# A change to a kernel

A Trainium2 kernel in raw Bass. Each change is traced through the code before it is run; then its result is given, and at the end why.

## The inputs

From the reference program:

~~~python
D_MODEL = 1024
BATCH = 1
SEQ = 1024
DEPTH = 1
GDN_HEADS = 4
GDN_HEAD_DIM = 128
GDN_WIDTH = GDN_HEADS * GDN_HEAD_DIM
GDN_CONV = 4
GDN_CHUNK = 64
DIL_HEADS = 8
DIL_HEAD_DIM = 64
DIL_WIDTH = DIL_HEADS * DIL_HEAD_DIM
DIL_PATTERNS = ((128, 1), (512, 4), (2048, 16))
BAND_BLOCK = 128
MIX_WIDTH = GDN_WIDTH + DIL_WIDTH
IN_COLS = 3 * GDN_WIDTH + GDN_WIDTH + 2 * GDN_HEADS + 3 * DIL_WIDTH
D_FF = 2816
FFN_CONV = 3
EPS = 1e-6
D_MIX = D_MODEL
D_A = D_MIX // 2
D_B = D_MIX - D_A
CHUNK = 128
H_A = 4
HD_A = D_A // H_A
H_B = 4
HD_B = D_B // H_B
CONV_W = 31
D_FF_2 = 4 * D_MODEL
IN_COLS_2 = 2 * D_A + 2 * D_B
_drawn_inputs = setup_inputs
def setup_inputs(seed=0):
    out = dict(first_inputs(seed))
    for name, value in second_inputs(seed + 1).items():
        if name != "x":
            out[name + "_2"] = value
    return out
def setup_inputs(seed=0):
    import zlib
    import numpy as np
    out = dict(_drawn_inputs(seed))
    spreads = {}
    factors = {'norm1_w': 3.159,
     'gdn_norm_w': 5.619,
     'norm2_w': 3.696,
     'sgu_ln_g_2': 4.012,
     'sgu_ln_b_2': 8.0,
     'conv_b_2': 3.793,
     'conv_ln_g_2': 2.751,
     'conv_ln_b_2': 7.267}
    for name, (base, spread) in spreads.items():
        noise = np.random.default_rng([zlib.crc32(name.encode()), seed]).standard_normal(out[name].shape)
        drawn = base * np.exp(spread * noise) if base else spread * noise
        out[name] = __import__('jax').numpy.asarray(drawn.astype(out[name].dtype))
    for name, factor in factors.items():
        out[name] = (out[name] * factor).astype(out[name].dtype)
    return out
~~~

## The kernel

This version passes the check below. Parts that the changes do not touch are left out, as marked.

~~~python
from contextlib import ExitStack
import numpy as np
import concourse.bass as bass
from concourse import mybir
F32 = mybir.dt.float32
F32R = mybir.dt.float32r
ACT = mybir.ActivationFunctionType
ALU = mybir.AluOpType
AX_X = mybir.AxisListType.X
P = 128
D = 1024
S = 1024
KT = D // P
TT = S // P
HALF = 512
EPS = 1e-6
GH = 4
AH = 8
FF1 = 2816 // P
FF2 = 4096 // P
LEVELS = 7
TAPS31 = 31
LN0 = 3
CUT31 = 384
U_QKVB, U_QKV, U_Z, U_OUT1 = 0, 12, 24, 28
U_DENSE = U_OUT1 + 2 * (KT + 3 * FF1 + 16 + KT + 2 * FF2)
# ... lines 27 to 30 left out
C_SG, C_SB = 109, 113
T_EQ, T_IK, T_BP, T_G, T_NGC, T_NGAM, T_GE, T_KE, T_N = 0, 4, 8, 12, 16, 20, 24, 28, 32
def first(ap, n):
    return ap.unsqueeze(2).broadcast_to([ap.shape[0], ap.shape[1], n])
def again(ap, n):
    return ap.unsqueeze(1).broadcast_to([ap.shape[0], n, ap.shape[1]])
SIGNALS = {
# ... lines 38 to 47 left out
FREES = {"out": "x_done", "group": "x_done", "gate": "u_evac", "up": "u_evac", "v": "v_gelu", "u": "u_gelu", "sig": "g_sig",
# ... lines 49 to 51 left out
VECTOR_US = {"prep": 1.28, "high": 0, "unit": 0.45, "cdiag": 0.8, "diag": 0.8, "cols": 0.15, "cvar": 0.15, "mean": 0.15, "var": 0.15,
             "inv": 0.15, "fcols": 0.15, "finv": 0.15, "fturn": 1.25, "spread": 0, "sq": 0, "turn": 0, "dev": 0, "sig": 0,
             "v": 0, "silu": 0, "ffn2": 0, "fin2": 0, "mhi": 0}
UNIT_US, GROUP_US, PASS_US = 5.44, 1.36, 0.66
EVACUATES = ("out", "group", "gate", "up", "val", "u")
class Dense:
    def __init__(self, kept=()):
        self.kept = kept
        self.order, self.total, self.counts = [], {}, {}
        self.tile, self.bank, self.act = {}, {}, {}
        self.singles, self.groups, self.shared = [], [], []
        self.at, self.matmul_us, self.vector_us = U_OUT1, 0.0, 0.0
        self.norms, self.gating, self.convs, self.taps = [], [], [], ([], [])
        self.block_one()
        self.block_two()
        assert self.at == U_DENSE and not (self.norms or self.gating or self.convs or any(self.taps))
# ... lines 68 to 83 left out
    def count(self, signal, *stage):
        return self.counts[signal, stage]
    def prep(self, k):
        if k < U_DENSE:
            self.put("high" if k in self.kept else "prep", k)
    def split_before(self, k):
        return k - sum(1 for m in self.kept if m < k)
    def background(self, until):
        for chain in (self.norms, self.gating, self.convs):
            while chain and chain[0] != "|" and self.vector_us + VECTOR_US.get(chain[0][0], PASS_US) <= until:
                self.put(*chain.pop(0))
            if chain and chain[0] == "|":
                chain.pop(0)
        while any(self.taps) and self.vector_us + PASS_US <= until:
            self.tap()
    def tap(self):
        even, odd = self.taps
        ahead = even and (self.lead < TAPS31 // 2 or not odd)
        self.lead += 1 if ahead else -1
        _, a, q, i = stage = (even if ahead else odd).pop(0)
        self.put(*stage)
        if i == 0:
            self.convs += ["|"] + self.conv_norm(a, q)
    def drain(self):
        while self.norms or self.gating or self.convs or any(self.taps):
            self.background(1e9)
    def finish(self, chain):
        while chain:
            item = chain.pop(0)
            if item != "|":
                self.put(*item)
    def single(self, stage, late=()):
        self.prep(self.at + 3)
        for item in late:
            self.put(*item)
        self.matmul_us = max(self.matmul_us, self.vector_us - UNIT_US) + UNIT_US
        self.background(self.matmul_us)
        n = len(self.singles)
        self.tile[stage], self.bank[stage] = self.at, (n % 3, self.singles[n - 3] if n >= 3 else None)
        self.singles.append(stage)
        self.at += 1
        self.put(*stage)
# ... lines 126 to 146 left out
    def square(self, r, k):
        return ([("acc", r, k - 2)] if k >= 3 else []) + [("sq", r, k)]
    def factor(self, r):
        return ["|", ("cols", r), "|", ("diag", r), "|", ("spread", r)]
    def halves(self, r):
        items = []
        for k in range(0, KT, 2):
            items += [("ax", r, k), ("ax", r, k + 1), ("al", r, k), ("al", r, k + 1)]
        return items
    def in_place(self, r):
        items = []
        for k in range(KT):
            items += [("fx", r, k)] + self.square(r + 1, k)
        return items + [("acc", r + 1, KT - 2), ("acc", r + 1, KT - 1)]
    def conv_norm(self, a, q):
        return [("cmean", a, q), "|", ("cvar", a, q), "|", ("cdiag", a, q), "|", ("cnorm", a, q), "|", ("clow", a, q)]
    def out(self, w, a, r, late=()):
        for n in range(KT):
            self.single(("out", w, a, n), late)
            late = self.square(r, n)
        return late + [("acc", r, KT - 2), ("acc", r, KT - 1)]
    def ffn1(self, a, p, late=()):
        for j in (2 * p, 2 * p + 1):
            self.single(("gate", a, j), late)
            self.put("two", a, j)
            self.single(("up", a, j), [("silu", a, j)])
            self.put("two", a, j + FF1)
            self.act[1, a, j] = len(self.act)
            late = [("fin", a, j), ("low", 1, a, j)]
        return late
    def ffn2(self, a, p, late=()):
        for j in (2 * p, 2 * p + 1):
            self.single(("ffn2", a, j), late)
            self.act[2, a, j] = len(self.act)
            late = [("fin2", a, j), ("low", 2, a, j)]
        return late
# ... lines 183 to 256 left out
def tiles_of(dense, a):
    units = {}
    for stage, k in dense.tile.items():
        if stage[0] in ("gate", "up") and stage[1] == a:
            units[stage[0], stage[2]] = k
        elif stage[:3] == ("down", 1, a):
            units["down", 2 * stage[3]], units["down", 2 * stage[3] + 1] = k, k + 1
    return units
class Mixers:
    TILES = (4, 7, 0, 3), (5, 6, 1, 2)
    BUSY = {"gc": 0.5, "kk": 0.5, "cor": 0.36, "join": 0.6, "cor6": 0.3, "join6": 0.3, "qk": 0.5, "kT": 0.5, "vT": 0.5,
# ... lines 268 to 272 left out
    ON = {"pe": "gc kk cor join qk kT vT kS u o SU ot vt sc tr pv".split(),
          "dve": "D LT U T AT v qd r St ov orec on og lo ttr mx dg blo".split(),
          "act": "gam E half cp6 ke uc sq osd oh vb exp pt bhi".split()}
    def __init__(self):
        self.needs = {}
        for c in range(TT):
            self.recurrence(c)
            self.attention(c)
        self.place()
    @staticmethod
    def steps(c):
        return [(0, 0), (0, 1), (1, 0), (1, 1), (2, 0), (3, 0)]
    @staticmethod
    def last_of(j):
        return 1 if j < 2 else 0
    @staticmethod
    def keys(c, j, m):
        n = P * (Mixers.TILES[c % 2][j] + 1)
        return m * HALF, min(n, (m + 1) * HALF), n
    def put(self, *stage, after=()):
        self.needs[stage] = [w for w in after if w[1] >= 0]
# ... lines 294 to 371 left out
    def busy(self, stage):
        if stage in self.BUSY:
            return self.BUSY[stage]
        return self.BUSY[{("cor", 6): "cor6", ("join", 6): "join6"}.get((stage[0], stage[-1]), stage[0])]
    LATE = {"pe": 0.3, "dve": 0.12, "act": 0.12}
    NEAR = 0.25
    def place(self):
        engine = {name: e for e, names in self.ON.items() for name in names}
        after = {stage: [] for stage in self.needs}
# ... lines 381 to 417 left out
    def bias(self, stage):
        return 0.0
    def in_order(self, after, missing):
        done, todo = [], [stage for stage, n in missing.items() if not n]
        while todo:
            stage = todo.pop()
            done.append(stage)
            for w in after[stage]:
                missing[w] -= 1
                if not missing[w]:
                    todo.append(w)
        return done
def program(nc, a, out):
    ctx = ExitStack()
    with ctx:
        def dram(name, shape):
            return nc.dram_tensor(name, shape, F32, kind="Internal").ap()
        x_s, qkvz_s, qkvb_s = dram("x_s", [P, KT, S]), dram("qkvz_s", [P, 16, S]), dram("qkvb_s", [P, 12, S])
        wl_s = dram("wl_s", [P, 3 * FF1, D])
        def sb(name, shape, dt=F32, where=ctx):
            return where.enter_context(nc.sbuf_tensor(name, shape, dt))
        def sem(name):
            return ctx.enter_context(nc.semaphore(name))
        PS = ctx.enter_context(nc.psum_tensor("PS", [P, 8, HALF], F32))
        def acc(s):
            return PS[:, 2 * s:2 * s + 2, :].rearrange("p a b -> p (a b)")
        def heads(bank):
            return PS[:, bank, :].rearrange("p (h t) -> p h t", h=4)
        corner = PS[:, 0, 0:256].rearrange("p (h t) -> p h t", h=GH)
        inverse = PS[:, 1, :].rearrange("p (n h t) -> p n h t", n=2, h=GH)
        par = sb("par", [P, 512])
        ident = sb("ident", [P, P])
        triu = sb("triu", [P, P])
        ones = sb("ones", [P, P])
        small = sb("small", [P, 256])
        bah, bal, baw = sb("bah", [P, 8, 8], F32R), sb("bal", [P, 8, 8], F32R), sb("baw", [P, 8, 8])
        tab = sb("tab", [P, TT, T_N])
        raw = sb("raw", [P, 2, D])
        wh, wl = sb("wh", [P, 4, D], F32R), sb("wl", [P, 4, D], F32R)
        hh, hl = sb("hh", [P, KT, S], F32R), sb("hl", [P, KT, S], F32R)
        with ExitStack() as z:
            strip, lmask = sb("strip", [P, S], where=z), sb("lmask", [P, LEVELS - 1, 64], where=z)
            neg, identc = sb("neg", [P, P], where=z), sb("identc", [P, 64], where=z)
            ch = sb("ch", [P, 2, 16, P], where=z)
            qkvb = sb("qkvb", [P, 2, 3, S], where=z)
            vb = sb("vb", [P, 2, TT, P], where=z)
            G = {n: sb(n, [P, GH, P], where=z) for n in "E gam LT AT v ke qd u St on og TTf".split()}
# ... lines 465 to 477 left out
            st = sb("st", [P, 4, S], where=z)
            cacc = sb("cacc", [P, 2, S], where=z)
            sqb = sb("sqb", [P, S], where=z)
# ... lines 481 to 498 left out
        def whs(slot):
            return wh[:, slot]
        def wls(slot):
            return wl[:, slot]
        def normed(k):
            return (hf if k // 2 % 2 == 0 else sqt)[:, k % 2]
        def span(a):
            return slice(a * HALF, a * HALF + HALF)
        def half_of(r):
            return 1 if r in (N_B, F_B, F_B + 1, N_B2, O_B) else 0
        def sums(r):
            return vg[:, 0] if r in (N_A, N_A2) else nacc[:]
        def squares(r, k):
            if r in (N_A, N_A2):
                return vg[:, 1 + k % 2]
            return vt[:, 2] if k % 2 == 0 else sq[:]
        def blocks(ap):
            return ap.rearrange("p (t n) -> p t n", n=P)
        def column(c):
            return par[:, c:c + 1]
        def x_ready(r, k):
            if r in (N_A, N_B):
                return count("x_done", "out", 1, r - N_A, k)
            if r in (N_A2, N_B2):
                return count("x_done", "out", 2, half_of(r), k)
            if r in (F_A, F_B):
                return count("x_done", "group", 1, half_of(r), FF1 // 2 - 1, k)
            if r in (O_A, O_B):
                return count("x_done", "group", 2, half_of(r), FF2 // 2 - 1, k)
            return count("x_done", "fx", r - 1, k)
        def readers_done(r):
            return 1 + unit_of[{N_A: ("out", 1, 0, KT - 1), N_B: ("out", 1, 1, KT - 1), F_A + 1: ("up", 0, FF1 - 1),
                                F_B + 1: ("up", 1, FF1 - 1), N_A2: ("out", 2, 0, KT - 1), N_B2: ("out", 2, 1, KT - 1)}[r]]
        def slot_free(f):
            fn, a, j = list(dense.act)[f]
            return unit_of["down", fn, a, j // 2] + 2
        def out_tile(t):
            return (vg if t < 2 else vt)[:, 2 * (t % 2):2 * (t % 2) + 2, :].rearrange("p a n -> p (a n)")
        def sent_before(k):
            return sum(1 for m in sent if m < k and m % 4 == k % 4)
        def final_bank(a, t):
            return 6 if a == 0 else (6, 0, 2, 4)[t]
        names = """const_loaded rows_loaded pack_loaded par_mm par_ready consts_set xt_mm x_written x_spilled w_hi w_lo
            w_used n_sq n_v n_sd n_diag n_R n_x n_hi n_lo n_lo_odd v_chain tap0 conv silu sq_init
            col_mm ba_loaded ba_hi ba_lo ba_mm ba_copied st_written phase_end tab_dve tab_act tab_mm tables_loaded
            gc_mm d_ready gam_ready e_ready kk_mm lt_ready i_ready lev_l lev_u lev_w lev_t tf_ready tx_ready
            qk_mm at_ready kT_mm ke_ready vT_mm v_ready qd_ready ks_mm r_ready u_mm u_ready o_mm su_mm s_ready
            o_sq o_v o_sd o_r on_ready ot_mm og_ready oh_ready ol_ready
            vt_mm vb_ready s_mm s_max s_neg s_exp dg_ready p_mm p_evac pv_mm b_hi b_lo
            x_done u_evac f_one f_two f_silu a_f a_hi a_lo r_relu d_mm q_sq q_acc q_cols q_v q_sd q_diag q_spread q_R
            h_x h_hi h_lo v_gelu v_turned v_copied v_neg v_ssq v_n m_mm m_b g_sig g_ready c_tap c_sum
            c_cen c_sq c_n c_silu u_gelu u_mul fin_mm fin_evac
            sg_mm gate_set halo sgu_loaded final_loaded""".split()
# ... lines 552 to 558 left out
        def end_phase(eng, n):
            eng.drain().then_inc(s["phase_end"], 1)
            eng.wait_ge(s["phase_end"], 5 * n)
        w_in, w_out, w_up, w_down = a["w_in"][0], a["w_out"][0], a["w_up"][0], a["w_down"][0]
        w_in2, w_out2, w_ff1, w_ff2 = a["w_in_2"][0], a["w_out_2"][0], a["w_ff1_2"][0], a["w_ff2_2"][0]
        def cols(w, c):
            return w.rearrange("(k p) n -> p k n", p=P)[:, :, bass.ds(c, P)]
        def rows(w, r):
            return w[bass.ds(r, P), :]
        mixers = Mixers()
        def step(c, j, m):
            return 6 * c + (2 * j + m if j < 2 else 2 + j)
        def soft(j):
            return sm[:] if j % 2 == 0 else raw[:]
# ... lines 573 to 579 left out
        def _(sp):
            def load(k, src, m=0, i=0, down=False):
                if k >= 2:
                    sp.wait_ge(s["w_lo"], k - 1 + m * i)
                dst = raw[:, k % 2] if down else raw[:, k % 2].rearrange("p (k n) -> p k n", k=KT)
                sp.dma_start(dst, src).then_inc(w_loaded[k % 2], 16)
# ... lines 586 to 601 left out
            ff = a["ffn_conv_w"][0].rearrange("a (r p) -> (a r) p", p=P)
            sp.dma_start(pack[0:88, 1], ff[0:88, :]).then_inc(s["pack_loaded"], 16)
            sp.dma_start(pack[0:44, 2], ff[88:132, :]).then_inc(s["pack_loaded"], 16)
            sp.dma_start(pack[0:124, 3], a["conv_w_2"][0].rearrange("a (r p) -> (a r) p", p=P)).then_inc(s["pack_loaded"], 16)
            for dst, src in ((small[:, 0:4], a["dt_bias"][0]), (small[:, 4:8], a["a_log"][0])):
                sp.dma_start(dst, src.partition_broadcast(P)).then_inc(s["rows_loaded"], 16)
            sp.dma_start(baw[:], w_in.rearrange("(k p) n -> p k n", p=P)[:, :, 2048:2056]).then_inc(s["ba_loaded"], 16)
            for n in range(12):
                load(U_QKVB + n, cols(w_in, 2056 + P * n))
            with sp.Fori(0, 3) as i:
                for u in range(4):
                    load(U_QKV + u, cols(w_in, (4 * i + u) * P), 4, i)
            for n in range(4):
                load(U_Z + n, cols(w_in, 1536 + P * n))
            for n in range(2):
                load(U_OUT1 + n, cols(w_out, P * n))
            end_phase(sp, 1)
            def chunk(c):
                if c >= 2:
                    sp.wait_ge(s["og_ready"], c - 1)
                sp.dma_start(ch[:, c % 2], qkvz_s[:, :, c * P:(c + 1) * P]).then_inc(ch_loaded[c % 2], 16)
            def pair(i):
                if i >= 2:
                    sp.wait_ge(s["s_mm"], 12 * (i - 1))
                sp.dma_start(qkvb[:, i % 2], qkvb_s.rearrange("p (m t) s -> p m t s", m=3)[:, :, i, :]).then_inc(pair_loaded[i % 2], 16)
# ... lines 627 to 647 left out
            def load(k, src, down=False):
                if k - 2 in kept:
                    sp.wait_ge(s["w_hi"], k - 1)
                else:
                    sp.wait_ge(s["w_lo"], dense.split_before(k - 1))
                dst = raw[:, k % 2] if down else raw[:, k % 2].rearrange("p (k n) -> p k n", k=KT)
                sp.dma_start(dst, src).then_inc(w_loaded[k % 2], 16)
                back(k - 1)
            def back(k):
                if k in kept:
                    sp.wait_ge(s["w_used"], k - 3)
                    if sent_before(k):
                        sp.wait_ge(st_free[k % 4], 112 + 16 * sent_before(k))
                    sp.dma_start(wl[:, k % 4].bitcast(F32), wl_s[:, kept[k]]).then_inc(tile_moved[k % 4], 16)
# ... lines 662 to 688 left out
        def _(pool):
            def norm_halves(q):
                for k in range(1, KT, 2):
                    pool.wait_ge(s["n_hi"], KT * q + k + 1)
                    nc.gpsimd.tensor_tensor(hl[:, k], normed(k), hh[:, k].bitcast(F32), ALU.subtract).then_inc(s["n_lo_odd"], 1)
            nc.gpsimd.memset(ones[:], 1.0).then_inc(s["consts_set"], 1)
            pool.wait_ge(s["const_loaded"], 32)
            pool.wait_ge(s["x_written"], KT)
            pool.dma_start(x_s, x[:]).then_inc(s["x_spilled"], 16)
            norm_halves(0)
            for n in range(12):
                pool.wait_ge(s["st_written"], n + 1)
                pool.dma_start(qkvb_s[:, n], st[:, n % 4]).then_inc(st_free[n % 4], 16)
            with pool.Fori(0, 3) as i:
                for u in range(4):
                    pool.wait_ge(s["st_written"], 13 + u + 4 * i)
                    pool.dma_start(qkvz_s[:, bass.ds(4 * i + u, 1), :], st[:, u:u + 1]).then_inc(st_free[u], 16)
            for n in range(4):
                pool.wait_ge(s["st_written"], U_Z + n + 1)
                pool.dma_start(qkvz_s[:, 12 + n], st[:, n]).then_inc(st_free[n], 16)
            for b in range(4):
                pool.wait_ge(st_free[b], 16 * 7)
            pool.wait_ge(s["x_spilled"], 16)
            end_phase(pool, 1)
            nc.gpsimd.memset(G["TTf"][:], 0.0).then_inc(s["consts_set"], 1)
# ... lines 714 to 717 left out
            for stage in dense.order:
                if stage[0] == "prep" and stage[1] in sent:
                    k = stage[1]
                    pool.wait_ge(s["w_lo"], dense.split_before(k + 1))
                    pool.dma_start(wl_s[:, sent[k]], wl[:, k % 4].bitcast(F32)).then_inc(st_free[k % 4], 16)
                elif stage == ("clow", 0, 3):
                    pool.wait_ge(s["h_lo"], count("h_lo", *stage))
                    nc.gpsimd.tensor_copy(cg[:, 2:6, 0:30], cg[:, 2:6, HALF:HALF + 30]).then_inc(s["halo"], 1)
                elif stage == ("clow", 1, 3):
                    pool.wait_ge(s["h_lo"], count("h_lo", *stage))
                    pool.dma_start(cg[:].rearrange("p a n -> p (a n)")[:, 0:D], a["final_g_2"].partition_broadcast(P))\
                        .then_inc(s["final_loaded"], 16)
                elif stage[0] == "fturn":
                    a_, t = stage[1:]
                    pool.wait_ge(s["fin_evac"], count("fin_evac", *stage))
                    at = a_ * HALF + t * P
                    pool.dma_start(out[0, at:at + P, :], out_tile(t)).then_inc(out_moved[t], 16)
        @block.scalar
        def _(act):
            A = nc.scalar.activation
            def prep(k, slot, m=0, i=0):
                act.wait_ge(w_loaded[k % 2], 16 * (k // 2 + 1) + 8 * m * i)
                if k >= 4:
                    act.wait_ge(s["w_used"], k - 3 + m * i)
                A(whs(slot), raw[:, k % 2], ACT.Copy).then_inc(s["w_hi"], 1)
            def square(r, k, xbase):
                act.wait_ge(s["x_written"], xbase + k + 1)
                if k >= 3:
                    act.wait_ge(s["n_acc"], 7 * (r - 1) + k - 2)
                A(sqt[:, k % 2] if k else nacc[:], x[:, k], ACT.Square).then_inc(s["n_sq"], 1)
            def norm_root(r):
                act.wait_ge(s["n_v"], r + 1)
                A(small[:, 16:24], small[:, 8:16], ACT.Sqrt).then_inc(s["n_sd"], 1)
            def norm_stats(r, xbase):
                for k in range(KT):
                    square(r, k, xbase)
                norm_root(r)
            def norm_halves(q):
                for k in range(KT):
                    act.wait_ge(s["n_x"], KT * q + k + 1)
                    A(hh[:, k], normed(k), ACT.Copy).then_inc(s["n_hi"], 1)
            for t in range(TT):
                act.wait_ge(tile_moved[t // 2], 16)
                if t:
                    act.wait_ge(s["n_sq"], t)
                A(acc(3), xin[:, t], ACT.Square, accum_out=small[:, 200 + t:201 + t]).then_inc(s["n_sq"], 1)
            norm_root(0)
            prep(0, 0)
            norm_halves(0)
            prep(1, 1)
            act.wait_ge(s["ba_loaded"], 16)
            A(bah[:], baw[:], ACT.Copy).then_inc(s["ba_hi"], 1)
            for n in range(12):
                prep(n + 2, (n + 2) % 4)
                act.wait_ge(s["w_used"], n + 1)
                if n >= 4:
                    act.wait_ge(st_free[n % 4], 16 * (n // 4))
                A(st[:, n % 4], acc(n % 2), ACT.Copy, scale=(0.125 if n < 4 else 1.0)).then_inc(s["st_written"], 1)
            act.wait_ge(s["st_written"], 12)
            A(sqb[:], st[:, 3], ACT.Square).then_inc(s["sq_init"], 1)
            with act.Fori(0, 3) as i:
                for u in range(4):
                    prep(U_QKV + u + 2, (u + 2) % 4, 4, i)
                    act.wait_ge(s["w_used"], U_QKV + u + 1 + 4 * i)
                    A(cacc[:, u % 2], acc(u % 2), ACT.Copy,
                      scale=par[:, bass.ds(C_CONV + 36 + 4 * i + u, 1)]).then_inc(s["tap0"], 1)
                    act.wait_ge(s["conv"], 12 * i + 3 * u + 3)
                    act.wait_ge(st_free[u], 48 + 16 * i)
                    A(st[:, u], cacc[:, u % 2], ACT.Silu).then_inc(s["silu"], 1)
                    act.wait_ge(s["silu"], 4 * i + u + 1)
                    act.wait_ge(s["col_mm"], 4 * i + u + 1)
                    A(sqb[:], st[:, u], ACT.Square).then_inc(s["st_written"], 1)
            act.wait_ge(s["ba_mm"], 1)
            A(cacc[0:8, 1, :], acc(2)[0:8], ACT.Copy).then_inc(s["ba_copied"], 1)
            for n in range(4):
                prep(U_Z + n + 2, (n + 2) % 4)
                act.wait_ge(s["w_used"], U_Z + n + 1)
                act.wait_ge(st_free[n], 96)
                A(st[:, n], acc(n % 2), ACT.Silu).then_inc(s["st_written"], 1)
                if n == 0:
                    act.wait_ge(s["rows_loaded"], 32)
                    act.wait_ge(s["tab_dve"], 1)
                    A(tmpt[:, 1], tmpt[:, 0], ACT.Sqrt).then_inc(s["tab_act"], 1)
                    act.wait_ge(s["tab_dve"], 2)
                    A(tmpt[:, 3, 0:32], tmpt[:, 2, 0:32], ACT.Sigmoid).then_inc(s["tab_act"], 1)
                    A(tmpt[:, 5, 0:32], tmpt[:, 4, 32:64], ACT.Exp, scale=-1.0).then_inc(s["tab_act"], 1)
                    A(small[:, 24:28], small[:, 4:8], ACT.Exp).then_inc(s["tab_act"], 1)
            act.wait_ge(s["tab_dve"], 4)
# ... lines 806 to 808 left out
            for stage in mixers.order["act"]:
# ... lines 810 to 829 left out
                elif name == "cp6":
                    act.wait_ge(s["lev_w"], 7 * c + 7)
                    if c:
                        act.wait_ge(s["u_mm"], c)
                    A(G["TTf"][0:64, :, 64:128], corner[0:64], ACT.Copy).then_inc(s["tx_ready"], 1)
                elif name == "ke":
                    act.wait_ge(s["kT_mm"], c + 1)
# ... lines 837 to 841 left out
                elif name == "uc":
                    act.wait_ge(s["u_mm"], c + 1)
                    if c:
                        act.wait_ge(s["o_mm"], c)
                        act.wait_ge(s["su_mm"], c)
                    A(G["u"][:], heads(0), ACT.Copy).then_inc(s["u_ready"], 1)
                elif name == "sq":
                    act.wait_ge(s["o_mm"], c + 1)
# ... lines 850 to 886 left out
            def evacuate(stage, dst, col, free, done_before):
                name, a_, j = stage
                J = j if name == "gate" else FF1 + j
# ... lines 890 to 901 left out
            def half_high(dst, src):
                A(dst, src, ACT.Copy).then_inc(s["h_hi"], 1)
# ... lines 904 to 1036 left out
        def _(dve):
            V_ = nc.vector
            TTo, STT, TS = V_.tensor_tensor, V_.scalar_tensor_tensor, V_.tensor_scalar
            chain = [0]
            def done(ins):
                chain[0] += 1
                ins.then_inc(s["v_chain"], 1)
                dve.wait_ge(s["v_chain"], chain[0])
            def prep(k, slot, m=0, i=0):
                dve.wait_ge(s["w_hi"], k + 1 + m * i)
                TTo(wls(slot), raw[:, k % 2], whs(slot).bitcast(F32), ALU.subtract).then_inc(s["w_lo"], 1)
            def add_square(r, k):
                if k < 1:
                    return
                dve.wait_ge(s["n_sq"], KT * r + k + 1)
                if k > 1:
                    dve.wait_ge(s["n_acc"], 7 * (r - 1) + k - 1)
                TTo(nacc[:], nacc[:], sqt[:, k % 2], ALU.add).then_inc(s["n_acc"], 1)
            def norm_inverse(r):
                if r:
                    dve.wait_ge(s["n_cols"], r)
                else:
                    dve.wait_ge(s["n_sq"], TT)
                TS(small[:, 8:16], PS[:, 5, 0:8] if r else small[:, 200:208], 1.0 / D, EPS, ALU.mult, ALU.add).then_inc(s["n_v"], 1)
                dve.wait_ge(s["n_sd"], r + 1)
                done(V_.reciprocal(small[:, 24:32], small[:, 16:24]))
            def norm_diagonal(r):
                norm_inverse(r)
                TTo(diag[:], again(ident[:], TT), first(small[:, 24:32], P), ALU.mult).then_inc(s["n_diag"], 1)
            def norm_factor(r):
                norm_diagonal(r)
                dve.wait_ge(s["n_R"], r + 1)
            def norm_halves(q, col):
                for k in range(KT + 1):
                    if k < KT:
                        if k >= 4:
                            dve.wait_ge(s["n_lo" if k % 2 == 0 else "n_lo_odd"], KT // 2 * q + k // 2 - 1)
                        STT(normed(k), x[:, k], par[:, col + k:col + k + 1], acc(3), ALU.mult, ALU.mult).then_inc(s["n_x"], 1)
                    if k % 2 == 1:
                        dve.wait_ge(s["n_hi"], KT * q + k)
                        TTo(hl[:, k - 1], normed(k - 1), hh[:, k - 1].bitcast(F32), ALU.subtract).then_inc(s["n_lo"], 1)
            def norm_in_place(col, r=None):
                for k in range(KT):
                    STT(x[:, k], x[:, k], par[:, col + k:col + k + 1], acc(3), ALU.mult, ALU.mult).then_inc(s["x_written"], 1)
                    if r is not None:
                        add_square(r, k - 1)
                if r is not None:
                    add_square(r, KT - 1)
            dve.wait_ge(s["const_loaded"], 32)
            dve.wait_ge(s["par_mm"], 1)
            V_.tensor_copy(par[:, 0:117], PS[:, 4, 0:117]).then_inc(s["par_ready"], 1)
            V_.tensor_copy(par[:, 128:216], PS[:, 4, 128:216]).then_inc(s["par_ready"], 1)
            V_.tensor_copy(par[:, 256:300], PS[:, 4, 256:300]).then_inc(s["par_ready"], 1)
            V_.tensor_copy(par[:, 384:508], PS[:, 4, 384:508]).then_inc(s["par_ready"], 1)
            for k in range(KT):
                dve.wait_ge(s["xt_mm"], k + 1)
                V_.tensor_copy(x[:, k], acc(k % 2)).then_inc(s["x_written"], 1)
                if k == 3:
                    norm_diagonal(0)
            prep(0, 0)
            dve.wait_ge(s["n_R"], 1)
            dve.wait_ge(s["par_ready"], 4)
            norm_halves(0, C_N1)
            prep(1, 1)
            dve.wait_ge(s["ba_hi"], 1)
            TTo(bal[:], baw[:], bah[:].bitcast(F32), ALU.subtract).then_inc(s["ba_lo"], 1)
            for n in range(12):
                prep(n + 2, (n + 2) % 4)
            with dve.Fori(0, 3) as i:
                for u in range(4):
                    prep(U_QKV + u + 2, (u + 2) % 4, 4, i)
                    dve.wait_ge(s["tap0"], 4 * i + u + 1)
                    for d in range(1, 4):
                        if d > 1:
                            dve.wait_ge(s["conv"], 12 * i + 3 * u + d - 1)
                        STT(cacc[:, u % 2, d:S], acc(u % 2)[:, 0:S - d],
                            par[:, bass.ds(C_CONV + 12 * (3 - d) + 4 * i + u, 1)], cacc[:, u % 2, d:S],
                            ALU.mult, ALU.add).then_inc(s["conv"], 1)
            prep(U_Z + 2, 2)
            dve.wait_ge(s["silu"], 12)
            dve.wait_ge(s["col_mm"], 12)
            dve.wait_ge(s["ba_mm"], 2)
            dve.wait_ge(s["rows_loaded"], 32)
            TS(tmpt[:, 0].rearrange("p (t c) -> p t c", c=8), PS[:, 7, 0:96].rearrange("p (t c) -> p t c", c=12)[:, :, 1:9],
               EPS, None, ALU.add).then_inc(s["tab_dve"], 1)
            ba = PS[:, 6, 0:64].rearrange("p (t c) -> p t c", c=8)
            done(TTo(tmpt[:, 4, 0:32].rearrange("p (t c) -> p t c", c=4), ba[:, :, 4:8], again(small[:, 0:4], TT), ALU.add))
            done(V_.tensor_copy(tmpt[:, 2, 0:32].rearrange("p (t c) -> p t c", c=4), ba[:, :, 0:4]))
            STT(tmpt[:, 4, 32:64], tmpt[:, 4, 0:32], -1.0, tmpt[:, 4, 0:32], ALU.mult, ALU.max).then_inc(s["tab_dve"], 1)
            dve.wait_ge(s["tab_act"], 4)
            def by_token(tile):
                return tile.rearrange("p (t c) -> p t c", c=8)
            done(V_.reciprocal(tmpt[:, 6], tmpt[:, 0]))
            TS(tab[:, :, T_EQ:T_EQ + 4], by_token(tmpt[:, 0])[:, :, 0:4], P * EPS, None, ALU.mult)
            V_.tensor_copy(tab[:, :, T_IK:T_IK + 4], by_token(tmpt[:, 1])[:, :, 4:8])
# ... lines 1132 to 1157 left out
            end_phase(dve, 1)
            TTo(identc[:], ident[:, 0:64], ident[:, 64:128], ALU.add).then_inc(s["i_ready"], 1)
            dve.wait_ge(s["tables_loaded"], 48)
            def by_head(out, in0, col, c, in1, op0, op1):
                for h in range(GH):
                    last = STT(out[:, h], in0[:, h], tab[:, c, col + h:col + h + 1], in1(h), op0, op1)
                return last
# ... lines 1165 to 1287 left out
            def half_low(dst, src, high):
                TTo(dst, src, high.bitcast(F32), ALU.subtract).then_inc(s["h_lo"], 1)
            def root_in(dst, bank, over, signal):
                TS(dst, PS[:, bank, 0:4], over, EPS, ALU.mult, ALU.add).then_inc(s[signal], 1)
            downs = 0
            for stage in dense.order:
# ... lines 1294 to 1319 left out
                elif name == "two":
                    J = stage[2]
# ... lines 1322 to 1452 left out
        def _(pe):
            mm, tr = nc.tensor.matmul, nc.tensor.transpose
            def unit(k, slot, bank, m=0, i=0, stats=None, mixed_last=False):
                pe.wait_ge(s["w_lo"], k + 1 + m * i)
                order = [4, 5, 6, 7, 0, 1, 2, 3] if mixed_last else list(range(KT))
                for kk in order:
                    if mixed_last and kk == 0:
                        pe.wait_ge(s["m_lo"], TT)
                    if stats is not None:
                        pe.wait_ge(s["n_lo" if kk % 2 == 0 else "n_lo_odd"], KT // 2 * stats + kk // 2 + 1)
                    cut = slice(kk * P, kk * P + P)
                    for n, (w, h) in enumerate(((whs, hh), (whs, hl), (wls, hh))):
                        for t in range(2):
                            last = mm(acc(bank)[:, t * HALF:(t + 1) * HALF], w(slot)[:, cut],
                                      h[:, kk, t * HALF:(t + 1) * HALF], start=kk == order[0] and n == 0,
                                      stop=kk == order[-1] and n == 2)
                last.then_inc(s["w_used"], 1)
            def down(k, slot, b, count, xw, m=0, i=0):
                pe.wait_ge(s["w_lo"], k + 1 + m * i)
                pe.wait_ge(s["a_lo"], count)
                for t in range(KT):
                    pe.wait_ge(s["x_written"], xw + t - 1)
                    cut = slice(t * P, t * P + P)
                    for n, (w, h) in enumerate(((whs, fh), (whs, fl), (wls, fh))):
                        for q in range(2):
                            last = mm(acc(2 + t % 2)[:, q * HALF:(q + 1) * HALF], w(slot)[:, cut],
                                      h[:, b, q * HALF:(q + 1) * HALF], start=n == 0, stop=n == 2)
                    last.then_inc(s["d_mm" if t < KT - 1 else "w_used"], 1)
            def columns(src, dst, stop):
                for t in range(TT):
                    last = mm(dst(t), src[:, t * P:(t + 1) * P], ones[:, 0:1], start=True, stop=True)
                last.then_inc(*stop)
            def norm_columns(r):
                pe.wait_ge(s["n_acc"], 7 * r)
                columns(nacc, lambda t: PS[:, 5, t:t + 1], (s["n_cols"], 1))
            def norm_factor(r):
                if r:
                    norm_columns(r)
                pe.wait_ge(s["n_diag"], r + 1)
                for t in range(2):
                    last = mm(acc(3)[:, t * HALF:(t + 1) * HALF], ones[:], diag[:, 4 * t:4 * t + 4, :], start=True, stop=True)
                last.then_inc(s["n_R"], 1)
            def tokens(u, dst, free):
                pe.wait_ge(s["w_lo"], u + 4)
                for t in range(TT):
                    free(t)
                    for kk in range(KT):
                        cut = slice(kk * P, kk * P + P)
                        for n, (w, h) in enumerate(((wh, hh), (wl, hh), (wh, hl))):
                            last = mm(dst(t), h[:, kk, t * P:(t + 1) * P], w[:, :, cut], start=kk == 0 and n == 0,
                                      stop=kk == KT - 1 and n == 2)
                    yield last, t
# ... lines 1505 to 1516 left out
                last.then_inc(s["xt_mm"], 1)
            pe.wait_ge(s["consts_set"], 1)
            pe.wait_ge(s["x_written"], KT)
            pe.wait_ge(s["par_ready"], 4)
            norm_factor(0)
            for n in range(12):
                if n >= 2:
                    pe.wait_ge(s["st_written"], n - 1)
                unit(n, n % 4, n % 2, stats=0 if n == 0 else None)
            pe.wait_ge(s["sq_init"], 1)
            with pe.Fori(0, 3) as i:
                for u in range(4):
                    pe.wait_ge(s["st_written"], 11 + 4 * i + u)
                    unit(U_QKV + u, u, u % 2, 4, i)
                    pe.wait_ge(s["st_written"], 12 + 4 * i + u)
                    for tt in range(TT):
                        last = mm(PS[:, 7, bass.ds(tt * 12 + 4 * i + u, 1)], sqb[:, tt * P:(tt + 1) * P], ones[:, 0:1],
                                  start=True, stop=True)
                    last.then_inc(s["col_mm"], 1)
            pe.wait_ge(s["ba_lo"], 1)
            for kk in range(KT):
                for n, (w, h) in enumerate(((bah, hh), (bah, hl), (bal, hh))):
                    for q in range(2):
                        last = mm(PS[0:8, 4 + q, :], w[:, kk, :], h[:, kk, q * HALF:(q + 1) * HALF],
                                  start=kk == 0 and n == 0, stop=kk == KT - 1 and n == 2)
            last.then_inc(s["ba_mm"], 1)
            for n in range(4):
                pe.wait_ge(s["st_written"], U_Z + n - 1)
                unit(U_Z + n, n, n % 2)
                if n == 0:
                    pe.wait_ge(s["ba_copied"], 1)
                    for t in range(TT):
                        last = tr(PS[:, 6, 8 * t:8 * t + 8], cacc[0:8, 1, t * P:(t + 1) * P], ident[0:8, 0:8])
                    last.then_inc(s["ba_mm"], 1)
                elif n == 2:
                    pe.wait_ge(s["tab_dve"], 3)
                    mm(PS[:, 5, 0:32], triu[:], tab[:, :, T_G:T_G + 4], start=True, stop=True)
                    mm(PS[:, 5, 32:64], ones[:], tab[:, :, T_G:T_G + 4], start=True, stop=True).then_inc(s["tab_mm"], 1)
            end_phase(pe, 1)
            def four(bank, left, right):
                for h in range(GH):
                    last = mm(heads(bank)[:, h], left[:, h], right[:, h], start=True, stop=True)
                return last
            def turn_tiles(bank, src):
                for h in range(GH):
                    last = tr(heads(bank)[:, h], src[:, h], ident[:])
                return last
            def both(dst, left, right):
                for h in range(GH):
                    for r in range(2):
                        q = slice(64 * r, 64 * r + 64)
                        last = mm(dst(q, h), left(q, h), right(q, h), start=True, stop=True)
                return last
            def unity(q, h):
                return ident[q, q]
            for stage in mixers.order["pe"]:
# ... lines 1573 to 1601 left out
                elif name == "join" and stage[2] < 6:
# ... lines 1603 to 1609 left out
                    both(lambda q, h: inverse[q, 0, h], back, lambda q, h: G["U"][q, h])
                    both(lambda q, h: inverse[q, 1, h], lambda q, h: G["U"][q, h], back).then_inc(s["lev_w"], 1)
                elif name == "join":
                    pe.wait_ge(s["lev_u"], 7 * c + 7)
# ... lines 1614 to 1695 left out
            def free(stage, at=1):
                before = bank_of[stage][at]
                if before is not None:
                    pe.wait_ge(s[FREES[before[0]]], count(FREES[before[0]], *before))
            def weights_ready(k):
                if k in kept:
                    pe.wait_ge(s["w_hi"], k + 1)
                    pe.wait_ge(tile_moved[k % 4], 32 + 16 * sum(1 for m in kept if m <= k and m % 4 == k % 4))
                else:
                    pe.wait_ge(s["w_lo"], dense.split_before(k + 1))
            def first_reader(stage, kk):
                name, a_ = stage[:2]
                if name == "gate" and stage[2] == 0:
                    return count("h_lo", "al", N_A + a_, kk)
                if name == "v" and stage[2] == 0:
                    return count("h_lo", "al", (F_A, F_B)[a_] + 1, kk)
                if name == "ffn2" and stage[2] == 0:
                    return count("h_lo", "al", (N_A2, N_B2)[a_], kk)
                if name == "out" and stage[1] == 2 and stage[3] == 0:
                    return count("h_lo", "mlow", stage[2], kk) if kk < GH else count("h_lo", "clow", stage[2], kk - GH)
                return 0
            def half_unit(stage, a_):
                k, bank = unit_of[stage], PS[:, bank_of[stage][0], :]
                weights_ready(k)
                free(stage)
                for kk in range(KT):
                    if first_reader(stage, kk):
                        pe.wait_ge(s["h_lo"], first_reader(stage, kk))
                    cut = slice(kk * P, kk * P + P)
                    mm(bank, wh[:, k % 4, cut], hh[:, kk, span(a_)], start=kk == 0, stop=False)
                    mm(bank, wh[:, k % 4, cut], hl[:, kk, span(a_)], start=False, stop=False)
                    last = mm(bank, wl[:, k % 4, cut], hh[:, kk, span(a_)], start=False, stop=kk == KT - 1)
                last.then_inc(s["w_used"], 1)
# ... lines 1729 to 1746 left out
            def token_sums(src, stage, signal):
                free(stage)
                for t in range(4):
                    last = mm(PS[:, bank_of[stage][0], t:t + 1], src[:, t * P:(t + 1) * P], ones[:, 0:1], start=True, stop=True)
                last.then_inc(s[signal], 1)
            def over_partitions(src, stage, signal):
                free(stage)
                mm(PS[:, bank_of[stage][0], :], ones[:], src, start=True, stop=True).then_inc(s[signal], 1)
# ... lines 1755 to 1813 left out
def shape_constants():
    at = np.arange(P)
    row, col = at[:, None] % 64, at[None, :64]
    halves = [(row // b % 2 == 1) & (col // b == row // b - 1) for b in (1 << l for l in range(LEVELS - 1))]
    dist = at[:, None] + (S - P) - np.arange(S)[None, :]
    held = sum(((dist >= 0) & (dist <= window) & (dist % step == 0)).astype(int) for window, step in ((128, 1), (512, 4), (2048, 16)))
    return {"c_ident": np.eye(P, dtype=np.float32),
            "c_triu": (at[:, None] <= at[None, :]).astype(np.float32),
            "c_levels": np.stack([-1.0 * w for w in halves], 1).astype(np.float32),
            "c_after": np.where(at[:, None] <= at[None, :], 0.0, -1e30).astype(np.float32),
            "c_strip": np.where(held > 0, np.log(np.maximum(held, 1)), -1e30).astype(np.float32)}
def kernel(**inputs):
    import concourse.bacc as bacc
    from concourse.bass_utils import run_bass_kernel_spmd
    arrays = {name: np.ascontiguousarray(value) for name, value in {**inputs, **shape_constants()}.items()}
    nc = bacc.Bacc("TRN2", target_bir_lowering=False, num_devices=1)
    a = {name: nc.dram_tensor("in_" + name, v.shape, F32, kind="ExternalInput").ap() for name, v in arrays.items()}
    out = nc.dram_tensor("out", (1, S, D), F32, kind="ExternalOutput").ap()
    program(nc, a, out)
    r = run_bass_kernel_spmd(nc, [{"in_" + name: v for name, v in arrays.items()}], core_ids=[0])
    return r.results[0]["out"]
~~~

## The check

Each version is built for the chip and then run in the instruction-level simulator with its race detector on. The run must end, and the outputs must be finite and agree with the reference within bounds. A version can fail by a data race, a semaphore race, a deadlock, NaN or inf, wrong values, a read of memory that it has not written, or a refusal by the build. The simulator fills memory that was never written with NaN and refuses most reads of bytes that still belong to an earlier tile. The race detector takes semaphore waits and drains, with what follows from them, as order. Queue order serves between TensorE's matmuls and transposes, except in the row-tile case below; on another engine it does not order a compute instruction's write after an earlier compute instruction's read, whatever the distance. It also counts as data races, when nothing orders them, two engines on one PSUM bank and 32-partition quadrant, reads included; two matmuls from different row tiles of one tiling mode into one bank and quadrant; and two Pool instructions in which different Q7 cores both read or both write the same 16 partitions, the cores being counted from each operand's start partition. A wait on an engine's compute instruction covers its earlier compute instructions. Most reads of SBUF or PSUM bytes last written under another tensor's name are refused, padding included.

## Change 1, to the kernel above

~~~diff
--- before.py
+++ after.py
@@ -450,7 +450,8 @@
         triu = sb("triu", [P, P])
         ones = sb("ones", [P, P])
         small = sb("small", [P, 256])
-        bah, bal, baw = sb("bah", [P, 8, 8], F32R), sb("bal", [P, 8, 8], F32R), sb("baw", [P, 8, 8])
+        bahl, baw = sb("bahl", [P, 8, 16], F32R), sb("baw", [P, 8, 8])
+        bah, bal = bahl[:, :, 0:8], bahl[:, :, 8:16]
         tab = sb("tab", [P, TT, T_N])
         raw = sb("raw", [P, 2, D])
         wh, wl = sb("wh", [P, 4, D], F32R), sb("wl", [P, 4, D], F32R)
@@ -539,7 +540,7 @@
         def final_bank(a, t):
             return 6 if a == 0 else (6, 0, 2, 4)[t]
         names = """const_loaded rows_loaded pack_loaded par_mm par_ready consts_set xt_mm x_written x_spilled w_hi w_lo
-            w_used n_sq n_v n_sd n_diag n_R n_x n_hi n_lo n_lo_odd v_chain tap0 conv silu sq_init
+            w_used n_sq n_v n_sd n_diag n_R n_x n_hi n_lo n_lo_odd v_chain tap0 conv silu
             col_mm ba_loaded ba_hi ba_lo ba_mm ba_copied st_written phase_end tab_dve tab_act tab_mm tables_loaded
             gc_mm d_ready gam_ready e_ready kk_mm lt_ready i_ready lev_l lev_u lev_w lev_t tf_ready tx_ready
             qk_mm at_ready kT_mm ke_ready vT_mm v_ready qd_ready ks_mm r_ready u_mm u_ready o_mm su_mm s_ready
@@ -608,7 +609,7 @@
             sp.dma_start(baw[:], w_in.rearrange("(k p) n -> p k n", p=P)[:, :, 2048:2056]).then_inc(s["ba_loaded"], 16)
             for n in range(12):
                 load(U_QKVB + n, cols(w_in, 2056 + P * n))
-            with sp.Fori(0, 3) as i:
+            for i in range(3):
                 for u in range(4):
                     load(U_QKV + u, cols(w_in, (4 * i + u) * P), 4, i)
             for n in range(4):
@@ -699,7 +700,7 @@
             for n in range(12):
                 pool.wait_ge(s["st_written"], n + 1)
                 pool.dma_start(qkvb_s[:, n], st[:, n % 4]).then_inc(st_free[n % 4], 16)
-            with pool.Fori(0, 3) as i:
+            for i in range(3):
                 for u in range(4):
                     pool.wait_ge(s["st_written"], 13 + u + 4 * i)
                     pool.dma_start(qkvz_s[:, bass.ds(4 * i + u, 1), :], st[:, u:u + 1]).then_inc(st_free[u], 16)
@@ -766,16 +767,14 @@
             norm_halves(0)
             prep(1, 1)
             act.wait_ge(s["ba_loaded"], 16)
-            A(bah[:], baw[:], ACT.Copy).then_inc(s["ba_hi"], 1)
+            A(bah, baw[:], ACT.Copy).then_inc(s["ba_hi"], 1)
             for n in range(12):
                 prep(n + 2, (n + 2) % 4)
                 act.wait_ge(s["w_used"], n + 1)
                 if n >= 4:
                     act.wait_ge(st_free[n % 4], 16 * (n // 4))
                 A(st[:, n % 4], acc(n % 2), ACT.Copy, scale=(0.125 if n < 4 else 1.0)).then_inc(s["st_written"], 1)
-            act.wait_ge(s["st_written"], 12)
-            A(sqb[:], st[:, 3], ACT.Square).then_inc(s["sq_init"], 1)
-            with act.Fori(0, 3) as i:
+            for i in range(3):
                 for u in range(4):
                     prep(U_QKV + u + 2, (u + 2) % 4, 4, i)
                     act.wait_ge(s["w_used"], U_QKV + u + 1 + 4 * i)
@@ -783,12 +782,16 @@
                       scale=par[:, bass.ds(C_CONV + 36 + 4 * i + u, 1)]).then_inc(s["tap0"], 1)
                     act.wait_ge(s["conv"], 12 * i + 3 * u + 3)
                     act.wait_ge(st_free[u], 48 + 16 * i)
-                    A(st[:, u], cacc[:, u % 2], ACT.Silu).then_inc(s["silu"], 1)
-                    act.wait_ge(s["silu"], 4 * i + u + 1)
-                    act.wait_ge(s["col_mm"], 4 * i + u + 1)
-                    A(sqb[:], st[:, u], ACT.Square).then_inc(s["st_written"], 1)
+                    if i < 2:
+                        A(st[:, u], cacc[:, u % 2], ACT.Silu).then_inc(s["silu"], 1)
+                        act.wait_ge(s["silu"], 4 * i + u + 1)
+                        if i or u:
+                            act.wait_ge(s["col_mm"], 4 * i + u)
+                        A(sqb[:], st[:, u], ACT.Square).then_inc(s["st_written"], 1)
+                    else:
+                        A(st[:, u], cacc[:, u % 2], ACT.Silu).then_inc(s["st_written"], 1)
             act.wait_ge(s["ba_mm"], 1)
-            A(cacc[0:8, 1, :], acc(2)[0:8], ACT.Copy).then_inc(s["ba_copied"], 1)
+            A(cacc[0:16, 1, :], acc(2)[0:16], ACT.Copy).then_inc(s["ba_copied"], 1)
             for n in range(4):
                 prep(U_Z + n + 2, (n + 2) % 4)
                 act.wait_ge(s["w_used"], U_Z + n + 1)
@@ -1099,10 +1102,10 @@
             norm_halves(0, C_N1)
             prep(1, 1)
             dve.wait_ge(s["ba_hi"], 1)
-            TTo(bal[:], baw[:], bah[:].bitcast(F32), ALU.subtract).then_inc(s["ba_lo"], 1)
+            TTo(bal, baw[:], bah.bitcast(F32), ALU.subtract).then_inc(s["ba_lo"], 1)
             for n in range(12):
                 prep(n + 2, (n + 2) % 4)
-            with dve.Fori(0, 3) as i:
+            for i in range(3):
                 for u in range(4):
                     prep(U_QKV + u + 2, (u + 2) % 4, 4, i)
                     dve.wait_ge(s["tap0"], 4 * i + u + 1)
@@ -1113,13 +1116,16 @@
                             par[:, bass.ds(C_CONV + 12 * (3 - d) + 4 * i + u, 1)], cacc[:, u % 2, d:S],
                             ALU.mult, ALU.add).then_inc(s["conv"], 1)
             prep(U_Z + 2, 2)
-            dve.wait_ge(s["silu"], 12)
-            dve.wait_ge(s["col_mm"], 12)
+            dve.wait_ge(s["st_written"], U_Z)
+            dve.wait_ge(s["col_mm"], 8)
             dve.wait_ge(s["ba_mm"], 2)
             dve.wait_ge(s["rows_loaded"], 32)
             TS(tmpt[:, 0].rearrange("p (t c) -> p t c", c=8), PS[:, 7, 0:96].rearrange("p (t c) -> p t c", c=12)[:, :, 1:9],
                EPS, None, ALU.add).then_inc(s["tab_dve"], 1)
-            ba = PS[:, 6, 0:64].rearrange("p (t c) -> p t c", c=8)
+            both = PS[:, 6, 0:128].rearrange("p (t c) -> p t c", c=16)
+            ba = tmpt[:, 7].rearrange("p (t c) -> p t c", c=8)
+            done(V_.tensor_copy(tmpt[:, 6].rearrange("p (t c) -> p t c", c=8), both[:, :, 8:16]))
+            done(TTo(ba, both[:, :, 0:8], tmpt[:, 6].rearrange("p (t c) -> p t c", c=8), ALU.add))
             done(TTo(tmpt[:, 4, 0:32].rearrange("p (t c) -> p t c", c=4), ba[:, :, 4:8], again(small[:, 0:4], TT), ALU.add))
             done(V_.tensor_copy(tmpt[:, 2, 0:32].rearrange("p (t c) -> p t c", c=4), ba[:, :, 0:4]))
             STT(tmpt[:, 4, 32:64], tmpt[:, 4, 0:32], -1.0, tmpt[:, 4, 0:32], ALU.mult, ALU.max).then_inc(s["tab_dve"], 1)
@@ -1523,22 +1529,22 @@
                 if n >= 2:
                     pe.wait_ge(s["st_written"], n - 1)
                 unit(n, n % 4, n % 2, stats=0 if n == 0 else None)
-            pe.wait_ge(s["sq_init"], 1)
-            with pe.Fori(0, 3) as i:
+            for i in range(3):
                 for u in range(4):
                     pe.wait_ge(s["st_written"], 11 + 4 * i + u)
                     unit(U_QKV + u, u, u % 2, 4, i)
-                    pe.wait_ge(s["st_written"], 12 + 4 * i + u)
-                    for tt in range(TT):
-                        last = mm(PS[:, 7, bass.ds(tt * 12 + 4 * i + u, 1)], sqb[:, tt * P:(tt + 1) * P], ones[:, 0:1],
-                                  start=True, stop=True)
-                    last.then_inc(s["col_mm"], 1)
+                    if 0 < 4 * i + u <= 8:
+                        pe.wait_ge(s["st_written"], 12 + 4 * i + u)
+                        for tt in range(TT):
+                            last = mm(PS[:, 7, bass.ds(tt * 12 + 4 * i + u, 1)], sqb[:, tt * P:(tt + 1) * P], ones[:, 0:1],
+                                      start=True, stop=True)
+                        last.then_inc(s["col_mm"], 1)
             pe.wait_ge(s["ba_lo"], 1)
             for kk in range(KT):
-                for n, (w, h) in enumerate(((bah, hh), (bah, hl), (bal, hh))):
+                for n, h in enumerate((hh, hl)):
                     for q in range(2):
-                        last = mm(PS[0:8, 4 + q, :], w[:, kk, :], h[:, kk, q * HALF:(q + 1) * HALF],
-                                  start=kk == 0 and n == 0, stop=kk == KT - 1 and n == 2)
+                        last = mm(PS[0:16, 4 + q, :], bahl[:, kk, :], h[:, kk, q * HALF:(q + 1) * HALF],
+                                  start=kk == 0 and n == 0, stop=kk == KT - 1 and n == 1)
             last.then_inc(s["ba_mm"], 1)
             for n in range(4):
                 pe.wait_ge(s["st_written"], U_Z + n - 1)
@@ -1546,7 +1552,7 @@
                 if n == 0:
                     pe.wait_ge(s["ba_copied"], 1)
                     for t in range(TT):
-                        last = tr(PS[:, 6, 8 * t:8 * t + 8], cacc[0:8, 1, t * P:(t + 1) * P], ident[0:8, 0:8])
+                        last = tr(PS[:, 6, 16 * t:16 * t + 16], cacc[0:16, 1, t * P:(t + 1) * P], ident[0:16, 0:16])
                     last.then_inc(s["ba_mm"], 1)
                 elif n == 2:
                     pe.wait_ge(s["tab_dve"], 3)
~~~

### Trace

1. Hunks in order.
- `bah`, `bal` become column ranges 0:8 and 8:16 of one F32R tensor `bahl` [P, 8, 16].
- Semaphore `sq_init` is dropped.
- The `Fori(0, 3)` loops of SP, Pool, ACT, DVE and PE become Python loops.
- ACT: the initial Square into `sqb` goes. For i < 2, Square v (v = 4i+u) waits `col_mm` >= v instead of v+1. For i = 2 there is no Square, and Silu itself increments `st_written`.
- ACT: the copy after `ba_mm` covers `cacc[0:16, 1]`.
- DVE: waits become `st_written` 24 and `col_mm` 8. The b/a values are summed from two 8-column parts through `tmpt[:, 6]` and `tmpt[:, 7]`.
- PE: column sums run only at trips 1 to 8. The b/a product has M = 16 in banks 4 and 5, and the transposes are 16 wide in bank 6.

2. Unrolled loops: do indices or counts change? SP `load` is called with k = 24-12+u = 12+u, m = 4, and i = 0, 1, 2, so the waits are `w_lo` >= 11+u+4i as before. `bass.ds` now receives plain integers: at i = 2, u = 3 the weight column is 11*128 and the `par` column is C_CONV+36+11. Each engine makes 12 trips, as before. Closed.

3. Column sums: does PE read the right square? PE trip v waits `st_written` >= 12+v, which after 12 earlier evacuations means Squares 0 to v-1. Trip 1 reads Square 0 into column 1, trip 5 reads Square 4 into column 5, and trip 8 reads Square 7 into column 8. DVE reads columns 1:9 of each 12. Column 0 and columns 9 to 11 are not read. All 64 values are written.

4. Can Square v overwrite `sqb` too early? Square 1 waits `col_mm` >= 1, given at PE trip 1 after reading Square 0. Square 7 waits 7, given at trip 7. Square 0 follows no earlier use of `sqb` in this loop. PE trip v needs only Square v-1, which needs `col_mm` v-1, so no cycle forms. DVE's `col_mm` 8 is the exact total.

5. Accumulator banks: PE trip v overwrites bank pair v%2, last used at trip v-2. It waits `st_written` >= 11+v. At trip 2 that is 13, Square 0, after `conv` 3 and tap 0. At trip 10 it is 21, Silu 8, after its conv wait. At trip 11 it is 22, Silu 9. Both readers are finished in each case.

6. `st` reuse: Silu v overwrites `st[:, u]`, which Square v-4 on ACT and Pool's DMA read. ACT waits `st_free[u]` >= 48+16i. At v = 8 this is 80, whose DMA v-4 followed Pool's `st_written` >= 17, so Square 4 is complete. The Z units wait 96, covering the DMAs of i = 2. Closed.

7. `cacc` reuse inside the loop. With `act.wait_ge(s["silu"], ...)` gone for i = 2, is the tap Copy ordered after the Silu two trips back, which reads the same half?
- Trip 8 writes half 0; Silu 6 was awaited with `silu` >= 7.
- Trip 9 writes half 1; Silu 7 was awaited with `silu` >= 8.
- Trip 10 writes half 0, read by Silu 8. ACT waits `w_used` >= 23, PE's trip 10, which first waited `st_written` >= 21, so Silu 8 is done.
- Trip 11 writes half 1, read by Silu 9. `w_used` 24 follows `st_written` >= 22, so Silu 9 is done.
The loop itself is closed.

8. After the loop: Silu 11 is `A(st[:, u], cacc[:, u % 2], ACT.Silu).then_inc(s["st_written"], 1)` with u = 3. It reads `cacc[:, 1]` and brings `st_written` to 24. The next ACT lines are `act.wait_ge(s["ba_mm"], 1)` and `A(cacc[0:16, 1, :], acc(2)[0:16], ACT.Copy)`. Does the wait imply 24? PE's trip 11 waits `st_written` >= 11+11 = 22 and computes its unit. The second wait, 12+11 = 23, now lies under `0 < 4 * i + u <= 8` and is skipped; it would not have reached 24 either. PE then waits `ba_lo`, issued by DVE long before, runs 32 matmuls and increments `ba_mm`. The first PE wait of 23 comes at Z unit 0, after that increment.

9. Could another route order Silu 11 before the Copy? Formerly ACT itself waited `silu` >= 12 right after Silu 11. DVE's `st_written` >= 24 and Pool's wait of 24 lead to nothing that the Copy awaits: `ba_mm` 1 depends on neither. Only ACT queue order remains. By the check's rule, queue order on an engine other than TensorE does not order a write after an earlier read. Silu 11 reads all 128 partitions of `cacc[:, 1, :]` and the Copy writes partitions 0 to 15 of the same bytes. The pair is unordered: a data race, on every schedule.

10. The b/a product: `bahl` columns 0:8 are written by ACT (`ba_hi`), columns 8:16 by DVE after that wait, and PE waits `ba_lo`. Both are written before the read. Each bank, 4 and 5, receives 16 accumulating matmuls, first kk = 0, n = 0, last kk = 7, n = 1. The result adds the tiny low-by-low term, harmless. `ba_copied` orders the transposes after the Copy; eight outputs of 16 columns fill 128 fp32 of bank 6.

11. The DVE sum: `tensor_copy` takes the low part to `tmpt[:, 6]`, then the add has one PSUM and one SBUF input. The Trainium skill's PSUM page allows at most one PSUM tensor input on VectorE, so this is legal. `done` orders each step, and the later reciprocal into `tmpt[:, 6]` follows them. The declaration of `tmpt` is left out, so slot 7 cannot be confirmed from the printed lines.

12. Weighing: sums, indices, banks and the loop's reuse hold. The certain fault is the `cacc` half 1 Copy after Silu 11 with no wait covering that read. Slot 7 of `tmpt` is an unseen detail and ranks far lower. The forecast is a data race on `cacc[0:16, 1]`, reported by the detector.

Verdict before the run: it fails with a data race (chance of passing: 6 in 100).

### Result

The version failed with a data race.

~~~text
RaceCondition: Single-core race (core 0)
WRITE(cacc) without proper synchronization with prior op READ(cacc) which is Activation instruction #88, but this WRITE is only synchronized with Activation instructions through #87.
Prior Instruction I-1482 : ACT Activation wait:S[st_free3]>=80 out=[dt.float32@st_set+3072:[[4096, 128], [1, 1024]]] in=[dt.float32@cacc_set+1024:[[2048, 128], [1, 1024]], 0, 1, 0] func=ActivationFunctionType.Silu  update:S[st_written]++1
Current Instruction I-1484 : ACT Activation wait:S[ba_mm]>=1 out=[dt.float32@cacc_set+1024:[[2048, 16], [1, 1024]]] in=[dt.float32@PS_set+2048:[[4096, 16], [1, 1024]], 0, 1, 0] func=ActivationFunctionType.Copy  update:S[ba_copied]++1
~~~

## Trying a fix

Steps 8 and 9 found this fault. I-1482, Activation #88, is trip 11's Silu with `st_free3` >= 80; I-1484 is the `ba_mm` Copy, ordered only through #87. ACT needs a wait for 24 on `st_written` before that Copy, as the removed `silu` wait gave; step 7 covers the loop's reuse.

~~~diff
--- before.py
+++ after.py
@@ -791,4 +791,5 @@
                     else:
                         A(st[:, u], cacc[:, u % 2], ACT.Silu).then_inc(s["st_written"], 1)
+            act.wait_ge(s["st_written"], U_Z)
             act.wait_ge(s["ba_mm"], 1)
             A(cacc[0:16, 1, :], acc(2)[0:16], ACT.Copy).then_inc(s["ba_copied"], 1)
~~~

The count is 12 evacuations, 8 Squares and 4 Silus, so Silu 11 alone brings `st_written` to 24 and the Copy then follows its read. All these increments come from earlier ACT instructions, so no deadlock arises, and later increments follow the wait. The risk left is a second fault hidden behind the first: slot 7 of `tmpt`, whose size is not printed, or the bounds after the changed product. A pass is likely. Chance of passing: 88 in 100.

The patched version passed the check.

The run confirms that the added wait removes the reported race and that the check finds no second fault behind it; slot 7 of `tmpt` and the changed product also pass. The patched version was not run on a chip. The patch cures the fault: ACT now waits for Silu 11 before the Copy. It gives up only the Copy's freedom to overlap that Silu, and keeps every line of the change.

## Why change 1 failed

The deciding rule is the check's: on an engine other than TensorE, queue order does not order a write after an earlier read. Before the change, ACT's own `act.wait_ge(s["silu"], 4 * i + u + 1)`, 12 at the last trip, protected the Copy; the change keeps that wait only for `i < 2`. The Trainium skill's PSUM page calls ScalarE's queue strict FIFO; harm on a chip is unsettled (not run).

The trace in hindsight. The forecast of a data race was right. Steps 8 and 9 decided it: the last `st_written` value that PE awaits before it increments `ba_mm` is lower than the one Silu 11 brings. Step 7's transitive argument for trips 10 and 11 holds: the patched version passes with no wait added inside the loop. Step 11's doubt about slot 7 of `tmpt`, whose declaration is left out, is settled by the patched version, which keeps those lines and passes.

To carry over. When a rewrite removes an engine's wait on its own last instruction in a loop, check the first write after the loop that reuses the buffer that instruction reads, and see whether the waits before that write imply that the instruction is complete: by the count it brings, by a wait that covers a later compute instruction of its engine, or by a drain.
